# Placing the next pair's q/k square-sum matmuls at the end of the fox attention pair loop

A Trainium2 kernel in raw Bass, reviewed for correctness before it was run.

## The reference

~~~python
import math
import jax, jax.numpy as jnp
from jax import lax
import numpy as np
D_MODEL = 1024
BATCH = 1
SEQ = 1024
DEPTH = 1
HEAD_DIM = 64
N_Q_HEADS = 8
N_KV_HEADS = 2
GQ = N_Q_HEADS // N_KV_HEADS
WINDOW = 128
BLOCK = 128
ROPE_THETA = 10000.0
D_A = N_Q_HEADS * HEAD_DIM
D_KV = N_KV_HEADS * HEAD_DIM
CHUNK = 128
N_GROUPS = 4
D_B = D_MODEL // 2
GROUP_W = D_B // N_GROUPS
EPS = 1e-6
NEG = -1e30
SPLIT_SIZES = [D_A, D_KV, D_KV, D_A,
               D_B, D_B, D_B,
               2 * D_MODEL]
SPLIT_IDX = [int(s) for s in np.cumsum(SPLIT_SIZES)[:-1]]
D_IN = int(sum(SPLIT_SIZES))
def _rms(x, g):
    xf = x.astype(jnp.float32)
    y = xf * lax.rsqrt(jnp.mean(xf * xf, axis=-1, keepdims=True) + EPS)
    return (y * g.astype(jnp.float32)).astype(x.dtype)
def _layernorm(x, g, b):
    xf = x.astype(jnp.float32)
    mu = jnp.mean(xf, axis=-1, keepdims=True)
    var = jnp.mean(jnp.square(xf - mu), axis=-1, keepdims=True)
    y = (xf - mu) * lax.rsqrt(var + EPS)
    return (y * g.astype(jnp.float32) + b.astype(jnp.float32)).astype(x.dtype)
def _rope(t, positions):
    half = HEAD_DIM // 2
    inv_freq = ROPE_THETA ** (-jnp.arange(half, dtype=jnp.float32) / half)
    ang = positions.astype(jnp.float32)[..., None] * inv_freq
    cos = jnp.cos(ang)[:, :, None, :]
    sin = jnp.sin(ang)[:, :, None, :]
    tf = t.astype(jnp.float32)
    t1, t2 = tf[..., :half], tf[..., half:]
    out = jnp.concatenate([t1 * cos - t2 * sin, t2 * cos + t1 * sin], axis=-1)
    return out.astype(t.dtype)
def _band(t):
    b, s, h, d = t.shape
    tb = t.reshape(b, s // BLOCK, BLOCK, h, d)
    prev = jnp.pad(tb[:, :-1], ((0, 0), (1, 0), (0, 0), (0, 0), (0, 0)))
    return jnp.concatenate([prev, tb], axis=2)
def _swa_with_sinks(q, k, v, sinks):
    b, s = q.shape[:2]
    nb = s // BLOCK
    qb = q.reshape(b, nb, BLOCK, N_KV_HEADS, GQ, HEAD_DIM)
    kb, vb = _band(k), _band(v)
    scores = jnp.einsum('bnqkgd,bnjkd->bnkgqj', qb, kb).astype(jnp.float32)
    scores = scores * (1.0 / math.sqrt(HEAD_DIM))
    qi = jnp.arange(BLOCK)[:, None]
    kj = jnp.arange(2 * BLOCK)[None, :]
    rel = qi + BLOCK - kj
    in_win = (rel >= 0) & (rel < WINDOW)
    blk = jnp.arange(nb)[:, None, None]
    valid = in_win[None] & ((blk > 0) | (kj[None] >= BLOCK))
    scores = jnp.where(valid[None, :, None, None], scores, NEG)
    sink = sinks.astype(jnp.float32).reshape(N_KV_HEADS, GQ)[None, None, :, :, None, None]
    sink = jnp.broadcast_to(sink, scores.shape[:-1] + (1,))
    probs = jax.nn.softmax(jnp.concatenate([scores, sink], axis=-1), axis=-1)[..., :-1]
    out = jnp.einsum('bnkgqj,bnjkd->bnqkgd', probs.astype(v.dtype), vb)
    return out.reshape(b, s, N_Q_HEADS * HEAD_DIM)
def _chunked_spatial_gating(u, v, ln_g, ln_b, w_s, b_s):
    b, s, _ = v.shape
    nc = s // CHUNK
    vn = _layernorm(v, ln_g, ln_b).reshape(b, nc, CHUNK, N_GROUPS, GROUP_W)
    causal = jnp.tril(jnp.ones((CHUNK, CHUNK), dtype=bool))
    w = jnp.where(causal[None], w_s, jnp.zeros((), w_s.dtype))
    sv = jnp.einsum('gts,bnsgc->bntgc', w, vn) + b_s.T[None, None, :, :, None]
    return u * sv.reshape(b, s, D_B)
def first_inputs(seed: int = 0) -> dict:
    key = jax.random.key(seed)
    ks = jax.random.split(key, 18)
    f32 = jnp.float32
    nrm = lambda k, shape, s: jax.random.normal(k, shape, f32) * s
    x = jax.random.normal(ks[0], (BATCH, SEQ, D_MODEL), f32)
    c = jax.random.normal(ks[1], (BATCH, D_MODEL), f32)
    positions = jnp.broadcast_to(jnp.arange(SEQ, dtype=jnp.int32), (BATCH, SEQ))
    return {
        "x": x,
        "c": c,
        "positions": positions,
        "w_ada": nrm(ks[2], (DEPTH, D_MODEL, 3 * D_MODEL), 0.5 * D_MODEL ** -0.5),
        "b_ada": nrm(ks[3], (DEPTH, 3 * D_MODEL), 0.02),
        "g_pre": 1.0 + nrm(ks[4], (DEPTH, D_MODEL), 0.05),
        "g_post": 1.0 + nrm(ks[5], (DEPTH, D_MODEL), 0.05),
        "w_in": nrm(ks[6], (DEPTH, D_MODEL, D_IN), D_MODEL ** -0.5),
        "sinks": nrm(ks[7], (DEPTH, N_Q_HEADS), 1.0),
        "ln_v_g": 1.0 + nrm(ks[8], (DEPTH, D_B), 0.05),
        "ln_v_b": nrm(ks[9], (DEPTH, D_B), 0.02),
        "w_s": nrm(ks[10], (DEPTH, N_GROUPS, CHUNK, CHUNK), CHUNK ** -0.5),
        "b_s": 1.0 + nrm(ks[11], (DEPTH, N_GROUPS, CHUNK), 0.1),
        "w_proj_a": nrm(ks[12], (DEPTH, D_A, D_MODEL), D_A ** -0.5),
        "w_proj_b": nrm(ks[13], (DEPTH, D_B, D_MODEL), D_B ** -0.5),
        "w_out": nrm(ks[14], (DEPTH, D_MODEL, D_MODEL), D_MODEL ** -0.5),
    }
def first_block(x, c, positions, w_ada, b_ada, g_pre, g_post, w_in, sinks,
              ln_v_g, ln_v_b, w_s, b_s, w_proj_a, w_proj_b, w_out):
    b, s, _ = x.shape
    c_act = jax.nn.silu(c)
    for l in range(DEPTH):
        ada = (c_act @ w_ada[l] + b_ada[l])[:, None, :]
        shift, scale, gate = jnp.split(ada, 3, axis=-1)
        h = _rms(x, g_pre[l]) * (1.0 + scale) + shift
        proj = h @ w_in[l]
        q, k, v, z_a, u_b, v_b, z_b, g_logits = jnp.split(proj, SPLIT_IDX, axis=-1)
        q = _rope(q.reshape(b, s, N_Q_HEADS, HEAD_DIM), positions)
        k = _rope(k.reshape(b, s, N_KV_HEADS, HEAD_DIM), positions)
        v = v.reshape(b, s, N_KV_HEADS, HEAD_DIM)
        y_a = _swa_with_sinks(q, k, v, sinks[l]) * jax.nn.silu(z_a)
        y_b = _chunked_spatial_gating(jax.nn.gelu(u_b, approximate=False),
                                      jax.nn.gelu(v_b, approximate=False),
                                      ln_v_g[l], ln_v_b[l], w_s[l], b_s[l])
        y_b = y_b * jax.nn.silu(z_b)
        gates = jax.nn.sigmoid(g_logits)
        gate_a, gate_b = jnp.split(gates, 2, axis=-1)
        merged = gate_a * (y_a @ w_proj_a[l]) + gate_b * (y_b @ w_proj_b[l])
        y = merged @ w_out[l]
        x = x + gate * _rms(y, g_post[l])
    return x
DEPTH_2 = 2
PLE_DIM = 256
N_MIXERS = 2
GLA_HEADS = 4
GLA_KEY_DIM = D_MODEL // 2
GLA_VAL_DIM = D_MODEL
GLA_DK = GLA_KEY_DIM // GLA_HEADS
GLA_DV = GLA_VAL_DIM // GLA_HEADS
GLA_GATE_RANK = 16
GLA_GATE_NORMALIZER = 16.0
GLA_CHUNK = 64
GLA_IN = 2 * GLA_KEY_DIM + 2 * GLA_VAL_DIM + GLA_GATE_RANK
FOX_HEADS = 16
FOX_WIDTH = D_MODEL
FOX_HD = FOX_WIDTH // FOX_HEADS
FOX_BLOCK = 128
FOX_IN = 4 * FOX_WIDTH + FOX_HEADS
N_GLA = (DEPTH_2 + 1) // 2
N_FOX = DEPTH_2 // 2
def rms_norm(x, g):
    xf = x.astype(jnp.float32)
    y = xf * lax.rsqrt(jnp.mean(xf * xf, axis=-1, keepdims=True) + EPS)
    return (y * g.astype(jnp.float32)).astype(x.dtype)
def to_heads(t, n_heads):
    b, s, w = t.shape
    return t.reshape(b, s, n_heads, w // n_heads).transpose(0, 2, 1, 3)
def gla_chunked(q, k, v, log_a):
    b_, h_, s_, dk = q.shape
    dv = v.shape[-1]
    n = s_ // GLA_CHUNK
    q = q.reshape(b_, h_, n, GLA_CHUNK, dk)
    k = k.reshape(b_, h_, n, GLA_CHUNK, dk)
    v = v.reshape(b_, h_, n, GLA_CHUNK, dv)
    cum = jnp.cumsum(log_a.reshape(b_, h_, n, GLA_CHUNK, dk), axis=3)
    q_in = q * jnp.exp(cum)
    k_in = k * jnp.exp(-cum)
    causal = jnp.tril(jnp.ones((GLA_CHUNK, GLA_CHUNK), dtype=bool))
    attn = jnp.where(causal, jnp.einsum('bhncd,bhnjd->bhncj', q_in, k_in), 0.0)
    o_intra = jnp.einsum('bhncj,bhnjv->bhncv', attn, v)
    cum_last = cum[:, :, :, -1:, :]
    k_dec = k * jnp.exp(cum_last - cum)
    decay_chunk = jnp.exp(cum_last[:, :, :, 0, :])
    def step(state, inp):
        k_n, v_n, d_n = inp
        new_state = state * d_n[..., None] + jnp.einsum('bhcd,bhcv->bhdv', k_n, v_n)
        return new_state, state
    xs = (jnp.moveaxis(k_dec, 2, 0), jnp.moveaxis(v, 2, 0), jnp.moveaxis(decay_chunk, 2, 0))
    init = jnp.zeros((b_, h_, dk, dv), jnp.float32)
    _, states = lax.scan(step, init, xs)
    o_inter = jnp.einsum('bhncd,nbhdv->bhncv', q_in, states)
    return (o_intra + o_inter).reshape(b_, h_, s_, dv)
def gla_mixer(h, w_in, w_a2, b_a, o_gain, w_out):
    b_, s_, _ = h.shape
    proj = h @ w_in
    q, k, v, g, a_lr = jnp.split(
        proj, [GLA_KEY_DIM, 2 * GLA_KEY_DIM, 2 * GLA_KEY_DIM + GLA_VAL_DIM, 2 * GLA_KEY_DIM + 2 * GLA_VAL_DIM], axis=-1)
    log_a = jax.nn.log_sigmoid((a_lr @ w_a2).astype(jnp.float32) + b_a.astype(jnp.float32)) / GLA_GATE_NORMALIZER
    qh = to_heads(q, GLA_HEADS).astype(jnp.float32) * (GLA_DK ** -0.5)
    kh = to_heads(k, GLA_HEADS).astype(jnp.float32)
    vh = to_heads(v, GLA_HEADS).astype(jnp.float32)
    ah = to_heads(log_a, GLA_HEADS)
    o = gla_chunked(qh, kh, vh, ah).astype(h.dtype)
    o = rms_norm(o.transpose(0, 2, 1, 3), o_gain).reshape(b_, s_, GLA_VAL_DIM)
    return (o * jax.nn.silu(g)) @ w_out
def fox_attention(q, k, v, log_f):
    b_, h_, s_, d = q.shape
    nq = s_ // FOX_BLOCK
    c = jnp.cumsum(log_f, axis=-1)
    q_blocks = jnp.moveaxis(q.reshape(b_, h_, nq, FOX_BLOCK, d), 2, 0)
    c_blocks = jnp.moveaxis(c.reshape(b_, h_, nq, FOX_BLOCK), 2, 0)
    starts = jnp.arange(nq, dtype=jnp.int32) * FOX_BLOCK
    key_pos = jnp.arange(s_, dtype=jnp.int32)
    scale = FOX_HD ** -0.5
    def block(args):
        qb, cb, start = args
        q_pos = start + jnp.arange(FOX_BLOCK, dtype=jnp.int32)
        logits = (jnp.einsum('bhqd,bhkd->bhqk', qb, k).astype(jnp.float32) * scale
                  + cb[..., :, None] - c[..., None, :])
        mask = key_pos[None, :] <= q_pos[:, None]
        probs = jax.nn.softmax(jnp.where(mask, logits, -jnp.inf), axis=-1)
        return jnp.einsum('bhqk,bhkd->bhqd', probs.astype(v.dtype), v)
    out = lax.map(block, (q_blocks, c_blocks, starts))
    return jnp.moveaxis(out, 0, 2).reshape(b_, h_, s_, d)
def fox_mixer(h, w_in, b_f, q_gain, k_gain, w_out):
    b_, s_, _ = h.shape
    proj = h @ w_in
    q, k, v, g, f_logit = jnp.split(proj, [FOX_WIDTH, 2 * FOX_WIDTH, 3 * FOX_WIDTH, 4 * FOX_WIDTH], axis=-1)
    log_f = jax.nn.log_sigmoid(f_logit.astype(jnp.float32) + b_f.astype(jnp.float32))
    qh = rms_norm(to_heads(q, FOX_HEADS), q_gain)
    kh = rms_norm(to_heads(k, FOX_HEADS), k_gain)
    vh = to_heads(v, FOX_HEADS)
    o = fox_attention(qh, kh, vh, log_f.transpose(0, 2, 1))
    o = o.transpose(0, 2, 1, 3).reshape(b_, s_, FOX_WIDTH)
    return (o * jax.nn.silu(g)) @ w_out
def second_inputs(seed: int = 0) -> dict:
    key = jax.random.key(seed)
    ks = jax.random.split(key, 20)
    f32 = jnp.float32
    nrm = lambda k, shape, fan_in: jax.random.normal(k, shape, f32) * (fan_in ** -0.5)
    gain = lambda k, shape: 1.0 + 0.02 * jax.random.normal(k, shape, f32)
    return {
        "x": jax.random.normal(ks[0], (BATCH, SEQ, D_MODEL), f32),
        "p": jax.random.normal(ks[1], (DEPTH_2, BATCH, SEQ, PLE_DIM), f32),
        "norm_mixer": gain(ks[2], (DEPTH_2, D_MODEL)),
        "gla_w_in": nrm(ks[3], (N_GLA, D_MODEL, GLA_IN), D_MODEL),
        "gla_w_a2": nrm(ks[4], (N_GLA, GLA_GATE_RANK, GLA_KEY_DIM), GLA_GATE_RANK),
        "gla_b_a": 0.1 * jax.random.normal(ks[5], (N_GLA, GLA_KEY_DIM), f32),
        "gla_o_norm": gain(ks[6], (N_GLA, GLA_DV)),
        "gla_w_out": nrm(ks[7], (N_GLA, GLA_VAL_DIM, D_MODEL), GLA_VAL_DIM),
        "fox_w_in": nrm(ks[8], (N_FOX, D_MODEL, FOX_IN), D_MODEL),
        "fox_b_f": 2.0 + 0.5 * jax.random.normal(ks[9], (N_FOX, FOX_HEADS), f32),
        "fox_q_norm": gain(ks[10], (N_FOX, FOX_HD)),
        "fox_k_norm": gain(ks[11], (N_FOX, FOX_HD)),
        "fox_w_out": nrm(ks[12], (N_FOX, FOX_WIDTH, D_MODEL), FOX_WIDTH),
        "ple_proj": nrm(ks[13], (DEPTH_2, PLE_DIM, D_MODEL), PLE_DIM),
        "ple_gate": nrm(ks[14], (DEPTH_2, D_MODEL, D_MODEL), D_MODEL),
        "ple_norm": gain(ks[15], (DEPTH_2, D_MODEL)),
        "final_norm": gain(ks[16], (D_MODEL,)),
    }
def second_block(x, p, norm_mixer, gla_w_in, gla_w_a2, gla_b_a, gla_o_norm, gla_w_out,
              fox_w_in, fox_b_f, fox_q_norm, fox_k_norm, fox_w_out,
              ple_proj, ple_gate, ple_norm, final_norm):
    h = x
    for i in range(DEPTH_2):
        hn = rms_norm(h, norm_mixer[i])
        j = i // N_MIXERS
        if i % N_MIXERS == 0:
            h = h + gla_mixer(hn, gla_w_in[j], gla_w_a2[j], gla_b_a[j], gla_o_norm[j], gla_w_out[j])
        else:
            h = h + fox_mixer(hn, fox_w_in[j], fox_b_f[j], fox_q_norm[j], fox_k_norm[j], fox_w_out[j])
        h = h + (p[i] @ ple_proj[i]) * jax.nn.sigmoid(rms_norm(h, ple_norm[i]) @ ple_gate[i])
    return rms_norm(h, final_norm)
def setup_inputs(seed=0):
    out = dict(first_inputs(seed))
    for name, value in second_inputs(seed + 1).items():
        if name != "x":
            out[name + "_2"] = value
    return out
def reference(
    x, c, positions, w_ada, b_ada, g_pre, g_post, w_in, sinks, ln_v_g, ln_v_b, w_s, b_s,
    w_proj_a, w_proj_b, w_out, p_2, norm_mixer_2, gla_w_in_2, gla_w_a2_2, gla_b_a_2,
    gla_o_norm_2, gla_w_out_2, fox_w_in_2, fox_b_f_2, fox_q_norm_2, fox_k_norm_2, fox_w_out_2,
    ple_proj_2, ple_gate_2, ple_norm_2, final_norm_2,
):
    x = first_block(
        x, c, positions, w_ada, b_ada, g_pre, g_post, w_in, sinks, ln_v_g, ln_v_b, w_s, b_s,
        w_proj_a, w_proj_b, w_out,
    )
    return second_block(
        x, p_2, norm_mixer_2, gla_w_in_2, gla_w_a2_2, gla_b_a_2, gla_o_norm_2, gla_w_out_2,
        fox_w_in_2, fox_b_f_2, fox_q_norm_2, fox_k_norm_2, fox_w_out_2, ple_proj_2, ple_gate_2,
        ple_norm_2, final_norm_2,
    )
_drawn_inputs = setup_inputs
def setup_inputs(seed=0):
    import zlib
    import numpy as np
    out = dict(_drawn_inputs(seed))
    spreads = {}
    factors = {'g_post': 2.891,
     'sinks': 8.0,
     'ln_v_g': 7.106,
     'ln_v_b': 8.0,
     'norm_mixer_2': 2.978,
     'gla_b_a_2': 2.836,
     'gla_o_norm_2': 6.101,
     'fox_q_norm_2': 8.0,
     'fox_k_norm_2': 8.0,
     'ple_norm_2': 8.0,
     'final_norm_2': 2.728}
    for name, (base, spread) in spreads.items():
        noise = np.random.default_rng([zlib.crc32(name.encode()), seed]).standard_normal(out[name].shape)
        drawn = base * np.exp(spread * noise) if base else spread * noise
        out[name] = __import__('jax').numpy.asarray(drawn.astype(out[name].dtype))
    for name, factor in factors.items():
        out[name] = (out[name] * factor).astype(out[name].dtype)
    return out
~~~

## The kernel before

This version failed with a data race:

~~~text
PsumBankConflict: PSUM bank conflict (core 0): Activation READ(psA) and the earlier PE WRITE(psA) both use PSUM bank 4, partitions 0-31, and nothing orders them: the earlier instruction is PE instruction #7057 and engine Activation is only synchronized with PE instructions through #7049. Two engines may not access one 2048-byte PSUM bank within the same 32-partition quadrant at the same time, reads included and whether or not their bytes overlap (here partitions 0-127 on PE and 0-127 on Activation): the bank is one single-ported RAM per partition and the hardware does not arbitrate. On trn2 the NEFF runs to completion and NRT reports TRAINIUM_NC_ERROR_TYPE_PSUM_COLLISION (NRT_EXEC_COMPLETED_WITH_ERR, code 1004), a colliding read can return corrupted data and a colliding Activation or DVE write is mostly dropped; measured for every pairing of a PE write, an Activation read or write and a DVE read or write in one block, clean across quadrants and across banks. Order the two with a semaphore wait, or put them on different banks. (neuron-cc's scheduler fences such pairs, in a pass concourse does not run; Tile serializes the accesses to each PSUM bank.)
Prior Instruction I-7671 :  PE Matmult out=[dt.float32@psA_set+494:[[2048, 128], [1, 2]]] in=[dt.float32@MATS_55_set+256:[[1280, 128], [64, 2]], dt.float32@FSQ_Q_174_set+896:[[1024, 128], [1, 128]]] start_tensor_calc=True stop_tensor_calc=True tile_size=(128, 128) tile_position=(0, 0)  update:S[fsum_full]++1
[cut]
~~~

Parts that the change does not touch are left out, as marked.

~~~python
from contextlib import ExitStack
import numpy as np
import concourse.bass as bass
from concourse import mybir
F32 = mybir.dt.float32
F32R = mybir.dt.float32r
I32 = mybir.dt.int32
ALU = mybir.AluOpType
ACT = mybir.ActivationFunctionType
AX = mybir.AxisListType
P = 128
D = 1024
S = 1024
KC = D // P
NB = S // P
HALF = 512
EPS = 1e-6
NEG = -1e30
SWA_HEADS, SWA_KV, HD = 8, 2, 64
GROUPS = 4
GLA_HEADS, GLA_RANK = 4, 16
GLA_NORMALIZER = 16.0
FOX_HEADS = 16
T_Q, T_K, T_V, T_G, T_VB, T_ZA, T_U, T_ZB = 0, 4, 5, 6, 22, 26, 30, 34
T_PJ, T_WO, T_LR, T_GLA, T_GO, T_PLE0 = 38, 46, 54, 55, 79, 87
T_F, T_FOX, T_FO, T_PLE1, N_TILES = 95, 96, 128, 136, 144
RAW_SLOTS, W_SLOTS = 2, 4
U_Q, U_K, U_V, U_G, U_VB, U_ZA, U_U, U_ZB = 0, 4, 5, 6, 22, 26, 30, 34
U_PJ, U_WO, U_LR, U_GLA, U_GO, U_PLE0 = 38, 54, 62, 63, 91, 99
U_F, U_FOX, U_FO, U_PLE1, N_UNITS = 115, 116, 148, 156, 172
GLA_UNITS = 7
PE_NORM = 2
PE_CHUNKS = 4
_COLS = [("g_pre", 8), ("g_post", 8), ("b_ada", 24), ("c", 8), ("norm0", 8), ("norm1", 8), ("ple0", 8),
         ("ple1", 8), ("final", 8), ("o_gain", 2), ("q_gain", 1), ("k_gain", 1), ("b_f", 1),
         ("inv_freq", 1), ("rope_sign", 1), ("eps", 1), ("eps64", 1), ("half_pi", 1)]
COL = {}
# ... lines 38 to 41 left out
N_COLS = _at
ROW = {"sinks": (0, 8), "ln_g": (8, 512), "ln_b": (520, 512), "b_s": (1032, 512), "b_a": (1544, 512)}
N_ROWS = 2056
MAT = {n: i for i, n in enumerate(["ident", "ones", "head_ones", "decay_sum", "spare", "causal_sum",
                                   "hide_all", "hide_prev", "hide_cur", "causal_w"])}
N_MATS = len(MAT)
def build(nc, xT, pT, pos, cols, rows, mats, w_ada, w_tiles, ws_t, w_a2, ple_w, outT):
    ctx = ExitStack()
    base = (nc.sbuf_base + 31) // 32 * 32
    KB = 1024
    def sb(name, shape, at, dt=F32):
        return nc.alloc_sbuf_tensor_at(name, shape, dt, offset=base + int(at * KB))
    def sem(name):
        return ctx.enter_context(nc.semaphore(name))
    AH = sb("AH", [P, KC, S], 0, F32R)
    AL = sb("AL", [P, KC, S], 32, F32R)
    Y = sb("Y", [P, KC, S], 64)
    RAW = sb("RAW", [P, RAW_SLOTS, D], 96)
    WH = sb("WH", [P, W_SLOTS, D], 104, F32R)
    WL = sb("WL", [P, W_SLOTS, D], 120, F32R)
    CC = 136
    MATS = sb("MATS", [P, N_MATS, P], CC)
    CC += N_MATS * 0.5
    IDR = sb("IDR", [P, P], CC, F32R)
    HIDE = sb("HIDE", [P, 3, P], CC + 0.5, F32R)
    CC += 2
    COLS = sb("COLS", [P, N_COLS], CC)
    SINK = sb("SINK", [P, SWA_HEADS], CC + 0.46875)
    ADA = sb("ADA", [P, 24], CC + 0.5)
    GS = sb("GS", [P, KC], CC + 0.59375)
    GG = sb("GG", [P, KC], CC + 0.625)
    CACT = sb("CACT", [P, KC], CC + 0.65625)
    assert CC + 0.6875 <= 144 and N_COLS * 4 <= 480
    X = sb("X", [P, KC, S], 144)
    SQ = sb("SQ", [P, 2, S], 176)
    SQL = sb("SQL", [P, 2, S], 196)
    TN = sb("TN", [P, 2, S], 184)
    RS = sb("RS", [P, S], 192)
    SPARE = sb("SPARE", [P, 1], 206.25)
    RC = sb("RC", [P, NB], 206.5)
    ASUM = [sb("ASUM_SCALE", [P, D], 176), sb("ASUM_SHIFT", [P, D], 180), sb("ASUM_GATE", [P, D], 188)]
    COS = sb("COS", [P, S], 196)
    SIN = sb("SIN", [P, S], 200)
    POSI = sb("POSI", [P, S], 64, I32)
    ANG = sb("ANG", [P, S], 68)
    TURN = sb("TURN", [P, S], 72)
    RED = sb("RED", [P, S], 76)
    ABSR = sb("ABSR", [P, S], 80)
    WADA = [sb("WADA_SCALE", [P, KC, D], 0), sb("WADA_SHIFT", [P, KC, D], 32), sb("WADA_GATE", [P, KC, D], 64)]
    Q = sb("Q", [P, 4, S], 144)
    K = sb("K", [P, P + S], 160)
    SKA = sb("SKA", [P, 2, 2, 2 * P], 207, F32R)
    SKB = sb("SKB", [P, 2, 2, 2 * P], 211, F32R)
    V = sb("V", [P, 1 + NB, P], 169)
    M1 = sb("M1", [P, S], 176)
    M2 = sb("M2", [P, S], 180)
    QX = sb("QX", [P, 2, 2, 4, P], 176, F32R)
    VSH = sb("VSH", [P, 2, 2, P], 184, F32R)
    VSL = sb("VSL", [P, 2, 2, P], 186, F32R)
    PR = sb("PR", [P, 2, 4, 2 * P], 188)
    PTH = sb("PTH", [P, 2, 4 * P], 196, F32R)
    PTL = sb("PTL", [P, 2, 4 * P], 200, F32R)
    SIG = sb("SIG", [P, 2, S], 80)
    NMAX = sb("NMAX", [P, 2, 4], 204)
    NM = sb("NM", [P, 2, 4], 204.0625)
    DEN = sb("DEN", [P, 2, 4], 204.125)
    ESUM = sb("ESUM", [P, 2, 4], 204.1875)
    SDIF = sb("SDIF", [P, 2, 4], 204.25)
    DENS = sb("DENS", [P, 2, 4], 204.3125)
    RDEN = sb("RDEN", [P, 2, 4], 204.375)
    NSINK = sb("NSINK", [P, 8], 204.4375)
    GV = sb("GV", [P, NB, HALF], 144)
    LNT = sb("LNT", [P, 2, HALF], 160)
    VNH = sb("VNH", [P, 2, HALF], 164, F32R)
    VNL = sb("VNL", [P, 2, HALF], 168, F32R)
    WSF = sb("WSF", [P, GROUPS, P], 172)
    WSH = sb("WSH", [P, GROUPS, P], 176, F32R)
    WSL = sb("WSL", [P, GROUPS, P], 178, F32R)
    LNG = sb("LNG", [P, HALF], 180)
    LNB = sb("LNB", [P, HALF], 182)
    BSB = sb("BSB", [P, GROUPS, P], 184)
    BN6 = sb("BN6", [P, NB, 6], 204.5)
    MV = sb("MV", [P, NB, 2], 204.75)
    RSTD = sb("RSTD", [P, NB], 204.8125)
    GU = sb("GU", [P, 2, S], 188)
    GA = sb("GA", [P, 2, S], 144)
    GB = sb("GB", [P, 2, S], 152)
    MB = sb("MB", [P, 2, S], 160)
    gates = nc.dram_tensor("gates", [16, P, S], F32).ap()
    park = nc.dram_tensor("park", [P, KC, S], F32).ap()
    fox_c = nc.dram_tensor("fox_c", [FOX_HEADS, S], F32).ap()
    psG = ctx.enter_context(nc.psum_tensor("psG", [P, 4, HALF], F32))
    psA = ctx.enter_context(nc.psum_tensor("psA", [P, 4, HALF], F32))
# ... lines 135 to 262 left out
    def gemm(pe, t, u, slot, b, halves=(0, 1), kw=range(KC), ka=range(KC), begun=1, fill=None, free=True, release=False):
# ... lines 264 to 274 left out
        kk = list(zip(kw, ka))
        if fill is None and not release:
            for h in halves:
                for n, (w, a) in enumerate(kk):
                    l = part(h, w, a, n == 0, n == len(kk) - 1)
        else:
            for n, (w, a) in enumerate(kk):
                if fill is not None:
                    pe.wait_ge(a_ready, KC * fill + a + 1)
                for h in halves:
                    l = part(h, w, a, n == 0, n == len(kk) - 1)
                if release and n < KC - 1:
                    l.then_inc(a_free, 1)
        if 1 in halves:
            l.then_inc(psum_full, 1)
    def gemm_slices(pe, t, u, slot, b, fill=None, begins=0, free=True):
        mark = Begin(1)
        order = [(h, c) for h in range(2) for c in range(KC)] if fill is None else [(h, c) for c in range(KC) for h in range(2)]
        def cut(h, c):
            if (h, c) == order[0]:
                pe.wait_ge(w_split, t + 1)
                if free:
                    pe.wait_ge(psum_free, u - 1)
            if fill is not None and h == 0:
                pe.wait_ge(a_ready, KC * fill + c + 1)
            ws, xs = slice(c * P, (c + 1) * P), slice(h * HALF, (h + 1) * HALF)
# ... lines 301 to 307 left out
    LAG = 4
# ... lines 309 to 335 left out
    ADA_DIRECT = [2, 2, 0]
# ... lines 337 to 371 left out
    def pe_swa(pe):
        def body(it, first, last=False):
            for i in range(4):
                u, n, r = it * 4 + i, it * 2 + i // 2, i % 2
                if r == 0:
                    pe.wait_ge(qs_ready, n + 1)
                if first and i == 0:
                    pe.wait_ge(kv_ready, 2)
                    pe.wait_ge(r_ready, 2)
                else:
                    pe.wait_ge(prob_ready, u)
                for bank in range(2):
                    hide = HIDE[:, 0:3:2, :] if first and i < 2 else HIDE[:, 1:3, :]
                    nc.tensor.matmul(psA[:, bank, :], IDR[:, :], hide.unsqueeze(1).to_broadcast([P, 2, 2, P]), start=True, stop=False)
                    for j in (2 * bank, 2 * bank + 1):
# ... lines 387 to 391 left out
                pe.wait_ge(prob_ready, u + 1)
                if not (first and i == 0):
                    pe.wait_ge(o_read, u)
                else:
# ... lines 396 to 399 left out
                l.then_inc(t_full, 1)
                if not (last and i == 3):
                    gemm(pe, u + (T_G + 1), u + (U_G + 1), (T_G + i + 1) % 4, (i + 1) % 2, halves=(0,))
                else:
# ... lines 404 to 466 left out
    def pe_out(pe, t0, u0, fill, begun=0, release=False):
        for j in range(begun, KC):
            gemm(pe, t0 + j, u0 + j, (t0 + j) % 4, (u0 + j) % 2, fill=fill if j == 0 else None, release=release and j == KC - 1)
    def act_table(f):
        nc.scalar.activation(SPARE[:, :], mat("ones")[:, 0:1], f)
# ... lines 472 to 477 left out
    def act_squares(act, k, j, src, ready):
        act.wait_ge(ready[0], ready[1])
        own = j == (PE_CHUNKS if k == PE_NORM else 0)
        late = j - PE_CHUNKS - 1 if k == PE_NORM else -1
        if own and k:
            act.wait_ge(sum_full, k)
        elif late >= 2:
            act.wait_ge(sq_late, late - 1)
        elif late < 0 and not own and (j >= 3 or k):
            act.wait_ge(sq_used, sq_base(k) + max(j - (1 if k == PE_NORM else 2), 0))
        dst = RS[:, :] if own else SQL[:, late % 2, :] if late >= 0 else SQ[:, j % 2, :]
# ... lines 489 to 521 left out
    def act_swa(act):
# ... lines 523 to 532 left out
        def body(it, first, last=False):
            for i in range(4):
# ... lines 535 to 546 left out
                act.wait_ge(t_full, u + 1)
                if not (first and i == 0):
                    act.wait_ge(o_full, u)
                nc.scalar.activation(PTH[:, :, :].rearrange("p a f -> p (a f)"), pair(1), ACT.Copy).then_inc(pt_high, 1)
                if not (first and i < 2):
                    act.wait_ge(gate_stored[i % 2], (it * 2 + i // 2) * 16)
                if first and i == 0:
                    act.wait_ge(ada_ready, 3)
                act.wait_ge(psum_full, u + (U_G + 1))
                nc.scalar.activation(SIG[:, i % 2, :], unit(i % 2), ACT.Sigmoid).then_inc(psum_free, 1)
                act.wait_ge(psum_free, u + (U_G + 1))
                act.dma_start(gates[u], SIG[:, i % 2, :]).then_inc(gate_stored[i % 2], 16)
                if r == 0 and not (last and i == 2):
                    cut(n + 1, (i // 2 + 1) % 2)
                act.wait_ge(o_full, u + 1)
                act.wait_ge(kv_ready, 2)
                nc.scalar.activation(Y[rows_, 0:4, bass.ds(n * P, P)], psA[rows_, 2, :].rearrange("p (j f) -> p j f", j=4),
                                     ACT.Copy).then_inc(o_read, 1)
                if not (last and i == 3):
                    act_table(ACT.Exp)
        act.wait_ge(kv_ready, 2)
# ... lines 568 to 745 left out
    SWA_STEPS = 4
    def dve_swa(dve):
# ... lines 748 to 757 left out
        def body(it, last=False):
            for i in range(4):
# ... lines 760 to 764 left out
                nc.vector.tensor_tensor(SDIF[:, b, :], NM[:, b, :], SINK[:, 4 * r:4 * r + 4], ALU.add).then_inc(nm_ready, 1)
                if r == 1 and not (last and i == 3):
                    cut(n + 1, (i // 2 + 1) % 2)
                dve.wait_ge(exp_done, u + 1)
# ... lines 769 to 881 left out
    DK, DV = P, 2 * P
    HALF_BLOCK = P // 2
    N_ST = NB - 1
    GRP = 2 * P
    QIH, QIL = sb("QIH", [P, S], 144, F32R), sb("QIL", [P, S], 148, F32R)
    KIH, KIL = sb("KIH", [P, S], 152, F32R), sb("KIL", [P, S], 156, F32R)
    GVH, GVL = sb("GVH", [P, NB, DV], 160, F32R), sb("GVL", [P, NB, DV], 168, F32R)
    KF = sb("KF", [P, S], 176)
    QF = sb("QF", [P, S], 180)
    DC = sb("DC", [P, S], 184)
    ATL = sb("ATL", [P, S], 184, F32R)
    KTH, KTL = sb("KTH", [P, NB, DK], 188, F32R), sb("KTL", [P, NB, DK], 192, F32R)
    ATF = sb("ATF", [P, S], 196)
    ATH = sb("ATH", [P, S], 200, F32R)
    WA2 = MATS[0:GLA_RANK + 1, 6:10, :].rearrange("p a f -> p (a f)")
    STF = sb("STF", [P, 2, DV], 204)
    ALR = sb("ALR", [P, S], 207)
    STH, STL = sb("STH", [P, 2, DV], 211, F32R), sb("STL", [P, 2, DV], 213, F32R)
    LAH = sb("LAH", [P, NB, P], 215)
    EX = sb("EX", [P, S], 215)
    OT = sb("OT", [P, 2, DV], 219)
    SQJ = sb("SQJ", [P, 2, DV], 176)
    MID, FD, FE = sb("MID", [P, NB], 222), sb("FD", [P, N_ST], 222.0625), sb("FE", [P, N_ST], 222.125)
    SSO, RTO = sb("SSO", [P, NB], 222.1875), sb("RTO", [P, NB], 222.25)
    PST = sb("PST", [P, 2, S], 196)
    PH, PL = sb("PH", [P, 2, S], 64, F32R), sb("PL", [P, 2, S], 72, F32R)
    PWH, PWL = sb("PWH", [P, 2, S], 80, F32R), sb("PWL", [P, 2, S], 88, F32R)
    RSB = sb("RSB", [P, S], 196)
    SG = sb("SG", [P, 2, S], 184)
# ... lines 911 to 954 left out
    GLA_FILL = [4, 4, 4, 2, 4, 2, 4, 2]
    GLA_FILL_TURN = {3: 2, 5: 2, 7: 0}
    GLA_AHEAD_LAST = 8
    GLA_FILL_LAST = [4, 4, 0, 1, 4, 3, 4, 2]
    GLA_FILL_TURN_LAST = {3: 2, 5: 2, 7: 4}
    GLA_BEGUN = 2
    GLA_CUT = {2: (0, 1), 3: (2, 3), 4: (4,), 5: (5,)}
    N_GLA_CUT = 6
# ... lines 963 to 984 left out
    def pe_gla_head(pe, h):
# ... lines 986 to 1039 left out
        for n in range(NB):
            if n + 2 < N_ST and n < 2:
                kv(n + 2)
            if n >= 4:
                fill(fills[n])
            if n % 2 == 0:
                if n >= 4:
                    pe.wait_ge(og_read, h * 4 + (n // 2 - 1))
                for m in (n, n + 1):
                    bs = slice(m * P, (m + 1) * P)
                    three(out(m), ATH[:, bs], ATL[:, bs], GVH[:, m, :], GVL[:, m, :], m == n, False)
            if n + 2 < N_ST and n >= 2:
                kv(n + 2)
            if n < 4:
# ... lines 1054 to 1234 left out
    X_EARLY = [[slice(0, 7)], [slice(0, 8, 2)]]
    X_LATE = [slice(7, 8), slice(1, 8, 2)]
# ... lines 1237 to 1267 left out
    SCALED_EARLY = 6
# ... lines 1269 to 1343 left out
    PAIRS = FOX_HEADS // 2
    FX, FKA = sb("FX", [P, 2, S], 144, F32R), sb("FKA", [P, 2, S], 152, F32R)
    FKB, FX2 = sb("FKB", [P, 2, S], 160, F32R), sb("FX2", [P, 2, S], 168, F32R)
    FVH, FVL = sb("FVH", [P, NB, 3 * HD], 176, F32R), sb("FVL", [P, NB, 3 * HD], 182, F32R)
    PF = sb("PF", [P, 2, HALF], 188)
    CF = sb("CF", [P, S], 160)
    FTH, FTL = sb("FTH", [P, 2, HALF], 192, F32R), sb("FTL", [P, 2, HALF], 204, F32R)
    EXF = sb("EXF", [P, S], 192)
    VF = sb("VF", [P, S], 200)
    CB = sb("CB", [P, 2, S], 208)
    FDR = sb("FDR", [P, HALF], 212)
    JUNK = sb("JUNK", [P, 2, S], 216, mybir.dt.bfloat16)
    LF = sb("LF", [P, S], 216)
    FSQ = [sb("FSQ_Q", [P, S], 216), sb("FSQ_K", [P, S], 208)]
    FREX = [sb("FREX_Q", [P, S], 216), sb("FREX_K", [P, S], 188)]
    FN = [Y[:, KC - 1, :], sb("FN_K", [P, S], 196)[:, :]]
    LFT, NCT = sb("LFT", [P, NB, FOX_HEADS], 220), sb("NCT", [P, NB, FOX_HEADS], 220.5)
    FHIDE = sb("FHIDE", [P, P], 221, F32R)
    FREC = sb("FREC", [P, 2, 2 * NB], 221.5)
    NMX, PB, FSPARE = sb("NMX", [P, 2 * NB], 221.625), sb("PB", [P, NB, 2], 221.6875), sb("FSPARE", [P, 1], 221.75)
    N_S = 2 * NB
    PIECES = [(r, h, n) for h in range(2) for r in range(2) for n in range(4 * (h + 1))]
    N_P = len(PIECES)
    ENDS = [PIECES.index((r, h, 4 * h + 3)) for h in range(2) for r in range(2)]
    SUMS_AT = HALF - 4 * NB
    FILL_MAX = [0, 0, 1, 1, 0, 1, 1, 1, 2, 0, 0, 2, 1, 1, 1, 1, 1, 1, 2]
    FILL_SUM = [3, 2, 1, 2, 1, 1, 1, 2, 1, 1, 1, 1, 1, 1, 1, 1, 1, 1, 1, 1, 1, 1, 2, 2]
    FILL_MAX_LAST = [0, 0, 0, 0, 0, 0, 0, 0, 0, 0, 0, 0, 1, 1, 1, 1, 1, 1, 1]
    FILL_SUM_LAST = [1, 1, 1, 1, 1, 1, 1, 1, 1, 1, 1, 1, 1, 1, 1, 1, 1, 1, 1, 1, 1, 0, 0, 0]
    def filled(n):
        return int(np.argmax(np.cumsum(FILL_SUM) + sum(FILL_MAX) >= n))
    Q_AT, K_AT = filled(16), filled(32)
# ... lines 1376 to 1403 left out
    ft_full = sem("ft_full")
    fexp_done = sem("fexp_done")
    ft_high = sem("ft_high")
    ft_ready = sem("ft_ready")
# ... lines 1408 to 1420 left out
        lo = max(n * P, h * HALF)
        return r, h, n, lo, (h + 1) * HALF - lo
    FOX_BEGUN = 2
    N_FOX_CUT = KC - 1
    def fox_tile(p, x):
        return p * 4 + (T_FOX + x), p * 4 + (U_FOX + x), (T_FOX + x) % 4, (U_FOX + x) % 2
    def pe_fox_sums(pe, p, x):
        pe.wait_ge(fsq_ready, p * 2 + (x + 1))
        for n in range(NB):
            at = SUMS_AT + x * 2 * NB + 2 * n
            l = nc.tensor.matmul(psA[:, 0, at:at + 2], FSQ[x][:, n * P:(n + 1) * P], mat("head_ones")[:, 0:P:HD], start=True, stop=True)
        l.then_inc(fsum_full, 1)
    def pe_fox_spread(pe, p, x):
        pe.wait_ge(frec_ready, p * 3 + (x + 2))
        if x:
            pe.wait_ge(fn_done, p * 2 + 1)
        for n in range(NB):
            l = nc.tensor.transpose(psA[:, n // 4, (n % 4) * P:(n % 4 + 1) * P],
                                    FREX[x][:, n * P:(n + 1) * P], mat("ident"))
        l.then_inc(fspread_full, 1)
    def pe_fox_in(pe):
        side_by_side((T_F, U_F, T_F % 4, U_F % 2), fox_tile(0, 0), 6)
        gemm(pe, *fox_tile(0, 1))
        pe.wait_ge(f_ready, 1)
        for n in range(NB):
            l = nc.tensor.transpose(psA[:, 0, n * FOX_HEADS:(n + 1) * FOX_HEADS], LF[0:FOX_HEADS, n * P:(n + 1) * P],
                                    mat("ident")[0:FOX_HEADS, 0:FOX_HEADS])
        l.then_inc(f_turned, 1)
        pe.wait_ge(f_ready, 2)
        for n in range(NB):
            for m in range(n + 1):
                l = nc.tensor.matmul(psA[0:FOX_HEADS, 2 + n // 4, (n % 4) * P:(n % 4 + 1) * P], LFT[:, m, :],
                                     mat("causal_sum" if m == n else "ones"), start=(m == 0), stop=(m == n))
        l.then_inc(f_turned, 1)
        v, gate = list(gemm_slices(pe, *fox_tile(0, 2))), list(gemm_slices(pe, *fox_tile(0, 3)))
        pe_fox_sums(pe, 0, 0)
        for cut in v[:4]:
            cut()
        pe_fox_sums(pe, 0, 1)
        for cut in v[4:6]:
            cut()
        pe.wait_ge(f_high, 1)
        for n in range(NB):
            l = nc.tensor.transpose(psA[:, 2, n * FOX_HEADS:(n + 1) * FOX_HEADS], CF[0:FOX_HEADS, n * P:(n + 1) * P],
                                    mat("ident")[0:FOX_HEADS, 0:FOX_HEADS])
        l.then_inc(f_turned, 1)
        pe_fox_spread(pe, 0, 0)
        for cut in v[6:12]:
            cut()
        pe_fox_spread(pe, 0, 1)
        for cut in v[12:] + gate:
            cut()
        pe.wait_ge(nct_ready, 1)
        pe.wait_ge(fset_ready, 1)
    def pe_fox_pair(pe, p, more):
        nxt = p + 1
        if more:
            queue = [cut for x in range(3) for cut in gemm_slices(pe, *fox_tile(nxt, x))]
            last = list(gemm_slices(pe, *fox_tile(nxt, 3)))
        else:
            one, two = [list(gemm_slices(pe, T_FO + j, U_FO + j, (T_FO + j) % 4, (U_FO + j) % 2, 7, 14 * j)) for j in range(FOX_BEGUN)]
            queue, last = [cut for c in range(0, 2 * KC, 2) for cut in one[c:c + 2] + two[c:c + 2]], []
        fill_max, fill_sum = (FILL_MAX, FILL_SUM) if more else (FILL_MAX_LAST, FILL_SUM_LAST)
        def fill(n, of=queue):
            for _ in range(n):
                if of:
                    of.pop(0)()
        def score(i, r, b):
            n = (i + 1) * P
            for at in range(0, n, HALF):
                ks = slice(at, min(at + HALF, n))
                out = psA[:, 2 * b + at // HALF, 0:ks.stop - at]
                last = ks.stop == n
                l = nc.tensor.matmul(out, FX[:, r, i * P:n], FKA[:, r, ks], start=True, stop=not last)
                if last:
                    l = nc.tensor.matmul(psA[:, 2 * b + i // 4, (i % 4) * P:(i % 4 + 1) * P], IDR[:, :], FHIDE[:, :], start=False, stop=True)
            l.then_inc(fs_full, 1)
        def row(r):
            pe.wait_ge(fmax_ready, p * N_S + NB * (r + 1))
            for n in range(NB):
                l = nc.tensor.transpose(psA[:, 2 + n // 4, (n % 4) * P:(n % 4 + 1) * P],
                                        NMX[:, r * NB + n:r * NB + n + 1].to_broadcast([P, P]), mat("ident"))
            l.then_inc(fm_full, 1)
        def turned(j):
            r, h, n, lo, w = piece(j)
            if j >= 2:
                pe.wait_ge(fexp_done, p * N_P + (j - 1))
            if j == 0:
                pe.wait_ge(fm_ready, p * 2 + 1)
                pe.wait_ge(fkb_ready, p * 2 + 2)
                pe.wait_ge(fx2_loaded, p * 32 + 32)
            elif PIECES[j] == (1, 0, 0):
                pe.wait_ge(fm_ready, p * 2 + 2)
            ks, qs, out = slice(n * P, (n + 1) * P), slice(lo, lo + w), psA[:, j % 2, 0:w]
            nc.tensor.matmul(out, FKA[:, r, ks], FX[:, r, qs], start=True, stop=False)
            l = nc.tensor.matmul(out, FKB[:, r, ks], FX2[:, r, qs], start=False, stop=lo > n * P)
            if lo == n * P:
                l = nc.tensor.matmul(psA[:, j % 2, 0:P], FHIDE[:, :], IDR[:, :], start=False, stop=True)
            l.then_inc(ft_full, 1)
        def weigh(j):
            r, h, n, lo, w = piece(j)
            pe.wait_ge(ft_ready, p * N_P + (j + 1))
            if j == 0:
                pe.wait_ge(fv_ready, p + 1)
            elif h and n == 0:
                pe.wait_ge(fo_read, p * 4 + (r + 1))
            vs = slice(HD * r, HD * r + P)
            _, l = three(psA[:, 2 + r, HALF - w:HALF], FVH[:, n, vs], FVL[:, n, vs], FTH[:, j % 2, 0:w], FTL[:, j % 2, 0:w],
                         n == 0, j in ENDS)
            l.then_inc(fpv_done, 1)
        for i in range(NB):
            if i == 0:
                pe.wait_ge(fqk_ready, p * 2 + 1)
                pe.wait_ge(fdup_ready, p * 2 + 1)
            elif i == 1:
                pe.wait_ge(fn_done, p * 2 + 2)
            else:
                pe.wait_ge(fmax_ready, p * N_S + (i - 1))
            fill(fill_max[i])
            score(i, 0, (i + 1) % 2)
        fill(fill_max[NB])
        row(0)
        pe.wait_ge(psum_free, p * 4 + (U_FOX + 3))
        for n in range(NB):
            l = nc.tensor.transpose(psA[:, n // 4, (n % 4) * P:(n % 4 + 1) * P], VF[:, n * P:(n + 1) * P], mat("ident"))
        l.then_inc(fv_turned, 1)
        for i in range(NB):
            fill(fill_max[NB + 2 + i])
            if i == 0:
                pe.wait_ge(fqk_ready, p * 2 + 2)
                pe.wait_ge(fdup_ready, p * 2 + 2)
                pe.wait_ge(fm_ready, p * 2 + 1)
            elif i == 1:
                pe.wait_ge(fv_ready, p + 1)
            else:
                pe.wait_ge(fmax_ready, p * N_S + (NB + i - 1))
            score(i, 1, (i + 1) % 2)
        fill(fill_max[2 * NB + 2])
        row(1)
        turned(0)
        turned(1)
        for j in range(N_P):
            fill(fill_sum[j])
            if more and j == N_P - 1:
                while queue:
                    fill(1)
                fill(2, last)
            weigh(j)
            if j + 2 < N_P:
                turned(j + 2)
            if more and j in (N_P - 4, N_P - 2):
                pe_fox_sums(pe, nxt, (j - (N_P - 4)) // 2)
        if more:
            fill(3, last)
            pe_fox_spread(pe, nxt, 0)
            fill(4, last)
            pe_fox_spread(pe, nxt, 1)
            fill(2 * KC, last)
            pe.wait_ge(fo_read, p * 4 + 4)
        while queue:
            fill(1)
    def pe_fox(pe):
        pe_fox_in(pe)
        with pe.Fori(0, PAIRS - 1) as p:
            pe_fox_pair(pe, p, True)
        pe_fox_pair(pe, PAIRS - 1, False)
    def act_fox_raw(act, p, x):
        act.wait_ge(psum_full, p * 4 + (U_FOX + x + 1))
        nc.scalar.activation(FSQ[x][:, :], fox_buf(x), ACT.Square).then_inc(fsq_ready, 1)
        nc.scalar.activation(FN[x], fox_buf(x), ACT.Copy).then_inc(psum_free, 1)
    def act_fox_root(act, p):
        act.wait_ge(fsum_full, p * 2 + 2)
        nc.scalar.activation(FREC[:, :, :].rearrange("p x n -> p (x n)"), psA[:, 0, SUMS_AT:HALF], ACT.Sqrt, bias=col("eps64")).then_inc(froot_ready, 1)
    def act_fox_qk(act, p):
        act.wait_ge(fn_done, p * 2 + 1)
        for r in range(2):
            nc.scalar.activation(FX[head_rows(r), r, :], FN[0][head_rows(r), :], ACT.Copy, scale=-1.0).then_inc(fqk_high, 1)
        act.wait_ge(fqk_high, p * 2 + 2)
        for r in range(2):
            act.dma_start(FX2[head_rows(r), r, :].bitcast(F32), FX[head_rows(r), r, :].bitcast(F32)).then_inc(fx2_loaded, 16)
        act.wait_ge(fn_done, p * 2 + 2)
        for r in range(2):
            nc.scalar.activation(FKA[head_rows(r), r, :], FN[1][head_rows(r), :], ACT.Copy, scale=8.0)
            nc.scalar.activation(FKA[other_rows(r), r, :], FN[1][head_rows(r), :], ACT.Copy, scale=8.0).then_inc(fdup_ready, 1)
    def act_fox_c(act, p, r):
        act.dma_start(CB[:, r, :], fox_c.rearrange("(p r) s -> p (r s)", r=2)[bass.ds(p, 1), r * S:(r + 1) * S].to_broadcast([P, S])).then_inc(cb_loaded[r], 16)
    def act_fox_v(act, p):
        act.wait_ge(psum_full, p * 4 + (U_FOX + 3))
        nc.scalar.activation(VF[:, :], fox_buf(2), ACT.Copy).then_inc(psum_free, 1)
    def act_fox_in(act):
        act.wait_ge(x_upd, KC * 2)
        act.dma_start(park, X[:, :, :]).then_inc(parked, 16)
    def act_fox_gates(act):
        act.wait_ge(parked, 32)
        fs = slice(0, FOX_HEADS)
        act.wait_ge(f_min, 1)
        nc.scalar.activation(EXF[fs, :], unit(U_F % 2)[fs, :], ACT.Abs, bias=col("b_f")[fs, :]).then_inc(psum_free, 1)
        act.wait_ge(psum_free, U_F + 1)
        alink(nc.scalar.activation(EXF[fs, :], EXF[fs, :], ACT.Exp, scale=-1.0))
        nc.scalar.activation(EXF[fs, :], EXF[fs, :], ACT.Ln, bias=mat("ones")[fs, 0:1]).then_inc(f_log, 1)
        nc.scalar.activation(FHIDE[:, :], HIDE[:, 2, :].bitcast(F32), ACT.Copy, scale=-1.0)
        act.wait_ge(f_turned, 1)
        act_fox_raw(act, 0, 0)
        act_fox_raw(act, 0, 1)
        act.wait_ge(f_turned, 2)
        nc.scalar.activation(CF[fs, :], pair(1)[fs, :], ACT.Copy).then_inc(f_high, 1)
        act.wait_ge(f_high, 1)
        act.dma_start(fox_c, CF[fs, :]).then_inc(c_stored, 16)
        act_fox_root(act, 0)
        act.wait_ge(f_turned, 3)
        nc.scalar.activation(NCT[:, :, :].rearrange("p n h -> p (n h)"), psA[:, 2, 0:NB * FOX_HEADS], ACT.Copy, scale=-1.0).then_inc(nct_ready, 1)
        act.wait_ge(c_stored, 16)
        for r in range(2):
            act_fox_c(act, 0, r)
        act_fox_qk(act, 0)
        act_fox_v(act, 0)
    def act_fox_pair(act, p, more):
        u, nxt = p * 4 + U_FOX, p + 1
        def row(r):
            act.wait_ge(fm_full, p * 2 + (r + 1))
            nc.scalar.activation(FX2[max_row(r), r, :], pair(1)[max_row(r), :], ACT.Copy).then_inc(fm_ready, 1)
        def exp(j):
            r, h, n, lo, w = piece(j)
            act.wait_ge(ft_full, p * N_P + (j + 1))
            if j >= 2:
                act.wait_ge(ft_ready, p * N_P + (j - 1))
            nc.scalar.activation(PF[:, j % 2, 0:w], psA[:, j % 2, 0:w], ACT.Exp, bias=PB[:, n, r:r + 1], scale=-1.0).then_inc(fexp_done, 1)
        def high(j):
            r, h, n, lo, w = piece(j)
            act.wait_ge(fexp_done, p * N_P + (j + 1))
            if j >= 2:
                act.wait_ge(fpv_done, p * N_P + (j - 1))
            nc.scalar.activation(FTH[:, j % 2, 0:w], PF[:, j % 2, 0:w], ACT.Copy).then_inc(ft_high, 1)
        if not more:
            act.wait_ge(fqk_ready, 2 * PAIRS)
        act.wait_ge(psum_full, u + 4)
        nc.scalar.activation(Y[:, bass.ds(p, 1), :].rearrange("p a f -> p (a f)"), fox_buf(3), ACT.Silu).then_inc(psum_free, 1)
        nc.scalar.activation(FSPARE[:, :], mat("ones")[:, 0:1], ACT.Exp)
        if not more:
            act_fill(act, 7, Y[:, 0, :], (fo_read, 4), 0)
            act_fill(act, 7, Y[:, 1, :], (fo_read, 8), 1)
        row(0)
        act.wait_ge(fv_turned, p + 1)
        for r in range(2):
            l = nc.scalar.activation(FVH[:, :, 2 * HD * r:2 * HD * r + HD], pair(0).rearrange("p (n f) -> p n f", f=P)[:, :, HD * r:HD * r + HD], ACT.Copy)
        l.then_inc(fv_high, 1)
        if not more:
            for j in range(2, N_FOX_CUT):
                act_fill(act, 7, Y[:, j, :], (fo_read, 4 * (j + 1)), j)
        row(1)
        for j in range(N_P):
            exp(j)
            high(j)
            if more and j == Q_AT:
                act_fox_raw(act, nxt, 0)
            if more and j == K_AT:
                act_fox_raw(act, nxt, 1)
            if not more and j == N_P // 2:
                act_early(act, 1)
        if more:
            nc.scalar.activation(FSPARE[:, :], mat("ones")[:, 0:1], ACT.Sqrt)
            act_fox_root(act, nxt)
            act_fox_c(act, nxt, 0)
            act_fox_v(act, nxt)
            act_fox_qk(act, nxt)
            act.wait_ge(fo_read, p * 4 + 4)
            act_fox_c(act, nxt, 1)
    def act_fox(act):
        act_fox_gates(act)
        with act.Fori(0, PAIRS - 1) as p:
            act_fox_pair(act, p, True)
        act_fox_pair(act, PAIRS - 1, False)
    def dve_fox_rec(dve, p):
        dve.wait_ge(froot_ready, p + 1)
        nc.vector.reciprocal(FREC[:, :, :].rearrange("p x n -> p (x n)"), FREC[:, :, :].rearrange("p x n -> p (x n)")).then_inc(frec_ready, 1)
        dve.wait_ge(frec_ready, p * 3 + 1)
    def dve_fox_rex(dve, x):
        nc.vector.tensor_copy(FREX[x][:, :].rearrange("p (n f) -> p n f", f=HD), FREC[:, x, :].unsqueeze(2).to_broadcast([P, 2 * NB, HD])).then_inc(frec_ready, 1)
    def dve_fox_norm(dve, p, x):
        dve.wait_ge(fspread_full, p * 2 + (x + 1))
        dve.wait_ge(psum_free, p * 4 + (U_FOX + x + 1))
        nc.vector.scalar_tensor_tensor(FN[x], FN[x], col("k_gain" if x else "q_gain"), pair(0), ALU.mult, ALU.mult).then_inc(fn_done, 1)
    def dve_fox_q(dve, p):
        for r in range(2):
            dve.wait_ge(fqk_high, p * 2 + (r + 1))
            nc.vector.scalar_tensor_tensor(FX[other_rows(r), r, :], FN[0][head_rows(r), :], -1.0, FX[head_rows(r), r, :].bitcast(F32),
                                           ALU.mult, ALU.subtract).then_inc(fqk_ready, 1)
    def dve_fox_k(dve, p):
        for r in range(2):
            dve.wait_ge(fdup_ready, p * 2 + (r + 1))
            nc.vector.scalar_tensor_tensor(FKB[head_rows(r), r, :], FN[1][head_rows(r), :], 8.0, FKA[head_rows(r), r, :].bitcast(F32),
                                           ALU.mult, ALU.subtract).then_inc(fkb_ready, 1)
    def dve_fox_gates(dve):
        fs = slice(0, FOX_HEADS)
        dve.wait_ge(psum_full, U_F + 1)
        nc.vector.tensor_scalar(LF[fs, :], unit(U_F % 2)[fs, :], col("b_f")[fs, :], 0.0, ALU.add, ALU.min).then_inc(f_min, 1)
        dve.wait_ge(f_min, 1)
        dve.wait_ge(f_log, 1)
        nc.vector.tensor_tensor(LF[fs, :], LF[fs, :], EXF[fs, :], ALU.subtract).then_inc(f_ready, 1)
        dve.wait_ge(f_turned, 1)
        nc.vector.tensor_copy(LFT[:, :, :].rearrange("p n h -> p (n h)"), psA[:, 0, 0:NB * FOX_HEADS]).then_inc(f_ready, 1)
        for r in range(2):
# ... lines 1723 to 1733 left out
    DIVIDE = {5: [(0, 0, 0), (0, 0, 1)], 6: [(0, 0, 2), (0, 0, 3)], 7: [(0, 0, 4)]}
    DIVIDE.update({9 + step: [(1, 0, step)] for step in range(5)})
    DIVIDE.update({17 + step: [(0, 1, step)] for step in range(5)})
    def dve_fox_pair(dve, p, more):
        u, nxt = p * 4 + U_FOX, p + 1
        def peak(i, r):
            s = r * NB + i
# ... lines 1741 to 1749 left out
        def low(j):
            r, h, n, lo, w = piece(j)
            dve.wait_ge(ft_high, p * N_P + (j + 1))
            nc.vector.tensor_tensor(FTL[:, j % 2, 0:w], PF[:, j % 2, 0:w], FTH[:, j % 2, 0:w].bitcast(F32), ALU.subtract).then_inc(ft_ready, 1)
        def divide(r, h, step):
            e = 2 * h + r
            hs, ds = head_rows(r), other_rows(r)
            if step == 0:
                dve.wait_ge(fpv_done, p * N_P + (ENDS[e] + 1))
            if step < 4:
                cs = slice(step * P, (step + 1) * P)
# ... lines 1761 to 1783 left out
        for i in range(NB):
            peak(i, 1)
        for j in range(N_P):
            low(j)
            for step in DIVIDE.get(j, ()):
                divide(*step)
            if not more and 2 + j < N_FOX_CUT:
                dve_low(7, 2 + j, Y[:, 2 + j, :])
        divide(1, 1, 0)
        if more:
            dve_fox_rec(dve, nxt)
            dve_fox_rex(dve, 0)
        divide(1, 1, 1)
# ... lines 1797 to 1800 left out
        if more:
            dve_fox_norm(dve, nxt, 0)
        divide(1, 1, 4)
        if more:
            dve_fox_norm(dve, nxt, 1)
            dve_fox_q(dve, nxt)
    def dve_fox(dve):
        dve.wait_ge(parked, 32)
# ... lines 1809 to 1897 left out
def _weight_tiles(x):
# ... lines 1899 to 1917 left out
    for h in range(GLA_HEADS):
        tiles += [gla[:, h * P:(h + 1) * P], gla[:, kd + h * P:kd + (h + 1) * P]]
        for o in (2 * kd, 2 * kd + vd):
            two = chunks(gla[:, o + 2 * h * P:o + 2 * (h + 1) * P])
            tiles += two[::-1] if o == 2 * kd and h % 2 else two
    tiles += chunks(x["gla_w_out_2"][0]) + chunks(x["ple_gate_2"][0])
    tiles.append(padded(fox[:, 4 * D:]))
# ... lines 1925 to 1929 left out
def _columns(x):
# ... lines 1931 to 1938 left out
    put("q_gain", np.tile(x["fox_q_norm_2"][0], 2))
    put("k_gain", np.tile(x["fox_k_norm_2"][0], 2))
# ... lines 1941 to 1963 left out
def kernel(**inputs):
# ... lines 1965 to 1984 left out
    args = [nc.dram_tensor(k, v.shape, mybir.dt.from_np(v.dtype), kind="ExternalInput").ap() for k, v in arrays.items()]
    out = nc.dram_tensor("outT", (KC, P, S), F32, kind="ExternalOutput").ap()
# ... lines 1987 to 1990 left out
~~~

## The change

The fox pair loop computes the next pair's per-head sums of squares on the PE while the current pair finishes, using spare columns of `psA` bank 0. The new schedule issues the q sums after the last use of that bank by the exponentials, with a wait on `fexp_done`, and the k sums after the last `weigh`. This keeps the sums inside the loop's tail, ahead of the root, reciprocal and spread steps, and orders them against the Activation reads of the bank.

~~~diff
--- before.py
+++ after.py
@@ -1567,10 +1567,13 @@
                 fill(2, last)
             weigh(j)
             if j + 2 < N_P:
                 turned(j + 2)
-            if more and j in (N_P - 4, N_P - 2):
-                pe_fox_sums(pe, nxt, (j - (N_P - 4)) // 2)
+            if more and j == N_P - 2:
+                pe.wait_ge(fexp_done, p * N_P + (N_P - 1))
+                pe_fox_sums(pe, nxt, 0)
+            if more and j == N_P - 1:
+                pe_fox_sums(pe, nxt, 1)
         if more:
             fill(3, last)
             pe_fox_spread(pe, nxt, 0)
             fill(4, last)
~~~

## The check

The check is the build for the chip, then a run in the instruction-level simulator with its race detector on. The run must end, and the outputs must be finite and agree with the reference within bounds. The ways it can end:

A. it passes
B. a data race: two accesses to the same memory (SBUF, PSUM or DRAM) that nothing orders, a PSUM bank conflict among them
C. a semaphore race: a wait that different increments can meet, or an increment or clear that is not ordered with a wait and can change what the wait sees
D. deadlock or hang: instructions wait on each other for ever, whether the build finds the cycle, the simulator stops, or the run times out
E. NaN or inf turns up in an output or on the way
F. wrong values: finite, but they differ from the reference by more than the check allows
G. a read of memory that was never written or still holds another tile's data, or an access out of bounds
H. the build refuses the kernel: no space, an operand or instruction that the hardware rules do not allow, or a check of the builder such as low-precision accumulation
I. the chip stops the program with an error

## The review, before the run

Sizes first. `N_P` is 2·(4+8) = 24, `SUMS_AT` is 512−32 = 480, and `psA` holds banks 4 to 7. `turned(j)` writes bank `j % 2` of `psA`, and `exp(j)` reads it.

**Old conflict.** At j = 20 the PE ran `turned(22)` into bank 0, then eight sums matmuls into bank 0. `exp(22)`'s furthest wait on the PE is `ft_full` 23, which `turned(22)` itself raises. The read could therefore meet the sums, although the columns differ (0:256 against 480:496). The Trainium skill, page "PSUM — Partial Sum Buffer", states that the unit of conflict is bank and quadrant, not address.

**New q sums.** At j = 22 there is no further `turned`, since 24 < 24 is false. The PE waits `fexp_done >= p*24 + 23`. Only `exp` raises `fexp_done`, 24 times per pair, so 23 means `exp(22)` has finished. The remaining `exp(23)` reads bank 1. `weigh(22)` also waits `ft_ready` 23, which comes after `exp(22)` through `high` and `low`.

**New k sums.** At j = 23 they follow `weigh(23)` and write bank 0, columns 496:512. No Activation or DVE access to bank 0 lies between `exp(22)` and `act_fox_root`. The visible part of `divide` handles output groups whose accumulators `weigh` puts in banks 2 and 3; its body is cut, so bank 0 being untouched there is inferred. `start=True` clears only written-bits, so the q sums survive, as they already do in `pe_fox_in`.

**Reader.** `act_fox_root(nxt)` waits `fsum_full >= nxt*2 + 2`. `pe_fox_in` gives 2 and each of the seven trips gives 2, so the count is exact. The next PE write to bank 0 is `pe_fox_spread(nxt, 0)`, which waits `frec_ready nxt*3 + 2`. That follows root, `froot_ready`, reciprocal and `dve_fox_rex(0)`. The same chain orders `exp(23)` before the spread writes bank 1.

**Deadlock.** The PE's new wait needs `exp(22)`, which needs `turned(22)`, issued at j = 20, and `ft_ready` 21. `weigh(23)` needs `high(23)` and `low(23)`, and neither needs the sums. Activation reaches root only after `high(23)`. DVE runs `divide(1,1,0)` on `fpv_done` 24, then waits for root. There is no cycle.

**`fsq_ready`.** `FILL_MAX` sums to 17, so `Q_AT` = 0 and `K_AT` = 9. Both raw steps run well before j = 22. The 48 queued slices equal 17 + 31, so the queue is empty at the end of the pair. The first slice of `last` needs `psum_free` from `act_fox_raw(nxt, 1)`, which was done at j = 9.

**SBUF reuse with longer lifetimes.**
- `FSQ_Q` (216) shares with `JUNK` and `FREX_Q`. The r = 1 peaks finish before `row(1)`, and `dve_fox_rex(0)` writes only after both sums through `froot_ready`. Safe.
- `FSQ_K` (208) shares with `CB[:, 0]`. `act_fox_c(nxt, 0)` is issued after the `fsum_full` wait. Safe.
- `FREX_K` (188) shares with `PF`. The last `PF` readers, `high(23)` and `low(23)`, precede it. Safe.
- `FX`, `FKA` and `FKB` are rewritten after `exp(23)` has seen `ft_full` 24, hence after `turned(23)`. Safe.

**Next trip.** `score(0)` writes bank 2 after `fo_read p*4 + 4`. `score(1)` reuses bank 0 after `fn_done p*2 + 2`. The last pair has `more` false and skips the changed code.

**Numerics.** The sums use the same operands and column order (x, n, r) that `FREC` expects. `eps64` with the key scale 8.0 gives the right normalisation. Nothing arithmetic changes.

**Least trusted.** The tail from root through `pe_fox_spread` and the cut DVE lines 1797–1800 lie behind the old failure, so the reported run does not cover them. The visible waits close.

A 0.82, B 0.08, C 0.01, D 0.03, E 0.01, F 0.03, G 0.01, H 0.005, I 0.005.

Forecast: A

## The result

The version failed with a data race.

~~~text
RaceCondition: Single-core race (core 0)
WRITE(X_64) without proper synchronization with prior op READ(FKA_159) which is PE instruction #9893, but this WRITE is only synchronized with PE instructions through #9886. The current op is SDMA packets on HWDGE queue of Activation (qActDynamicHW) engines 0,1,2,3,4,5,6,7,8,9,10,11,12,13,14,15 (#79 on engine 0).
Prior Instruction I-8063 :  PE Matmult wait:S[fexp_done]>=180 out=[dt.float32@psA_set+512:[[2048, 128], [1, 384]]] in=[dt.float32r@FX_158_set+640:[[2048, 128], [1, 384]], dt.float32r@FKA_159_set+640:[[2048, 128], [1, 128]]] start_tensor_calc=True stop_tensor_calc=False tile_size=(128, 128) tile_position=(0, 0) 
Current Instruction I-10567 : ACT DMACopy out=[dt.float32@X_64_set:[[8192, 128], [2048, 4], [1, 1024]]] in=[dt.float32@park_set:[[2048, 512], [1, 1], [1, 1024]]] queue=qActDynamicHW mode=Copy oob_is_err=True cce_op=AluOpType.bypass single_packet=False ant_dge_precooked=False  update:S[x_early]+=16
~~~

## The repair

A later version passed the same check. Against the failing version:

~~~diff
--- before.py
+++ after.py
@@ -1672,19 +1672,19 @@
                 act_fill(act, 7, Y[:, j, :], (fo_read, 4 * (j + 1)), j)
         row(1)
         for j in range(N_P):
             exp(j)
             high(j)
             if more and j == Q_AT:
                 act_fox_raw(act, nxt, 0)
             if more and j == K_AT:
                 act_fox_raw(act, nxt, 1)
-            if not more and j == N_P // 2:
+            if not more and j == ENDS[2] + 1:
                 act_early(act, 1)
         if more:
             nc.scalar.activation(FSPARE[:, :], mat("ones")[:, 0:1], ACT.Sqrt)
             act_fox_root(act, nxt)
             act_fox_c(act, nxt, 0)
             act_fox_v(act, nxt)
             act_fox_qk(act, nxt)
             act.wait_ge(fo_read, p * 4 + 4)
             act_fox_c(act, nxt, 1)
~~~

## Why

**Fault.** The race is in the last pair, which the change does not touch. Every line the change removes or adds is guarded by `more`. The cause is in `act_fox_pair`: `if not more and j == N_P // 2:` followed by `act_early(act, 1)`. This starts a DMA from `park` into part of `X` while the PE still reads the bytes under it.

**Addresses.** `X` starts at 144 and each of its eight chunks takes 4 KB. `FX` is at 144, `FKA` at 152, `FKB` at 160 and `FX2` at 168, each with two 4 KB slots indexed by `r`. `X_EARLY[1]` holds `slice(0, 8, 2)`, and the tool's destination `[2048, 4]` steps two chunks at a time. Chunks 0, 2, 4 and 6 are exactly the `r = 0` slots of those four tensors. `FKA[:, 0]` lies under chunk 2.

**When `r = 0` ends.** `PIECES` runs `for h in range(2) for r in range(2)`, so the blocks are:
- j 0–3: `r = 0`
- j 4–7: `r = 1`
- j 8–15: `r = 0`
- j 16–23: `r = 1`

`ENDS` is 3, 7, 15, 23. `N_P // 2` is 12, in the middle of the second `r = 0` block. It would be the first piece after `r = 0` if `r` were the outer loop.

**The message.** The last pair has p = 7, so `p * N_P` is 168. `turned(13)` waits `fexp_done` at 168 + 12 = 180, the wait printed. It is piece (0, 1, 5): `lo` is 640, the width is 384, and the bank is 13 % 2 = 1. These are the offset 640, the 384 columns and `psA_set+512` of the message.

At j = 12 the Activation engine's furthest wait on the PE is `exp(12)`'s `ft_full` at 181, the end of `turned(12)`. The PE then runs one filling slice, `weigh(11)` and `turned(13)`. The six instructions between #9886 and #9893 fit the slice and `weigh(11)`, whose helper bodies are left out. Nothing orders the DMA after `turned(13)`, and `turned(14)` and `turned(15)` are equally exposed.

**Why it appears now.** The earlier run stopped at the bank conflict at PE #7057. This run got past that point and reached the last pair at #9893. The defective line was already in the kernel before.

**Repair.** The one changed line moves the call to `j == ENDS[2] + 1`, which is 16. `exp(16)` waits `ft_full` at 168 + 17, so `turned(16)` has completed. PE matmuls complete in program order, so `turned(15)`, the last reader of any `r = 0` slot, has completed too. `turned(16)` onward reads slot 1 only. This is real ordering, a cure and not a silenced check.

By the same count j = 15 would already be enough, since `exp(15)` waits for `turned(15)`; not run. No line of the repair touches the moved sums, so their new placement stands in the version that passed.

**Not settled.** The body of `act_early` is left out, so any wait inside it is known only from the tool's figure #9886. No run shows what values the racing kernel would have produced.

## On a chip

It could do harm on a chip: the DMA may replace `FX`, `FKA`, `FKB` and `FX2` data of head `r = 0` with residual values before `turned(13)` to `turned(15)` read them, giving wrong scores with no error, depending on timing. This rests on the addresses and waits in the code and on the skill pages, by which engines synchronise with each other only through semaphores; not run.

## The review in hindsight

The review forecast A. Its account of the moved sums holds, and they stand in the version that passed.

The step that went wrong is not the line "`FX`, `FKA` and `FKB` are rewritten after `exp(23)` has seen `ft_full` 24, hence after `turned(23)`. Safe." That is true of `act_fox_qk(act, nxt)`, which is called under `more`, and of the DVE steps that wait on it, so it speaks for the looped pairs. The wrong step was to set the last pair aside with "The last pair has `more` false and skips the changed code." That line is true of the change, but it left the last pair's own writers of these buffers unchecked.

The printed code pointed to the other writer: `act_early(act, 1)` at `N_P // 2`, `X_EARLY` with `slice(0, 8, 2)`, and `X` allocated at 144 like `FX`. The body of `act_early` is left out, but these lines were enough to ask which `r` slots are still read at j = 12. Listing `PIECES` in order shows `r = 0` running to j = 15.

The review did see that the old failure left later code uncovered. It named only the tail of the repeated pair, although the last pair lay behind that failure as well.

## What to carry to other kernels

When a run stops at its first fault, everything after that point is untested, including branches the fix does not touch; review the peeled last trip of a loop as carefully as the changed lines. For each buffer that shares an address, list its writers separately for the looped trips and for the last one. Where a reload is triggered by a piece index, enumerate the piece order and check that the index lies at or past the last reader, and that the wait made there covers that reader.
